# Reordering the hand-over from attention to the branch projection, chunked residual load, and rebalanced work in the norm, embed and group-start phases

A Trainium2 kernel in raw Bass, reviewed for correctness before it was run.

## The reference

~~~python
import math
import jax, jax.numpy as jnp
from jax import lax
import numpy as np
D_MODEL = 2048
BATCH = 1
SEQ = 256
DEPTH = 1
DEC_BATCH = 1
DEC_SEQ = 256
PAST_LEN = 128
HEAD_DIM = 128
NA_HEADS = 8
GQA_Q_HEADS = 8
GQA_KV_HEADS = 2
GRID_W = 64
NA_ROWS_MAX = 8
NA_COLS = 16
NA_QCOL_BLOCK = 16
NA_KCOL_BLOCK = NA_QCOL_BLOCK + NA_COLS
Q_BLOCK = 128
ROPE_THETA = 10000.0
PLE_DIM = 256
D_FF = -(-8 * D_MODEL // (3 * 256)) * 256
RMS_EPS = 1e-6
NEG_INF = -1e30
NA_WIDTH = NA_HEADS * HEAD_DIM
GQA_Q_WIDTH = GQA_Q_HEADS * HEAD_DIM
GQA_KV_WIDTH = GQA_KV_HEADS * HEAD_DIM
IN_COLS = 3 * NA_WIDTH + GQA_Q_WIDTH + 2 * GQA_KV_WIDTH + 2 * D_MODEL
kernel_name = "hybrid_natten_gqa_sandwich_encoder"
def rmsnorm(x, g):
    xf = x.astype(jnp.float32)
    y = xf * lax.rsqrt(jnp.mean(xf * xf, axis=-1, keepdims=True) + RMS_EPS)
    return (y * g.astype(jnp.float32)).astype(x.dtype)
def neighbourhood_attention(q, k, v, rpb):
    B, S, H, Dh = q.shape
    rows = S // GRID_W
    kh = min(NA_ROWS_MAX, rows)
    n_cb = GRID_W // NA_QCOL_BLOCK
    scale = 1.0 / math.sqrt(Dh)
    qc = np.arange(GRID_W).reshape(n_cb, NA_QCOL_BLOCK)
    cs = np.clip(qc - NA_COLS // 2, 0, GRID_W - NA_COLS)
    kc0 = np.clip(np.arange(n_cb) * NA_QCOL_BLOCK - NA_COLS // 2, 0, GRID_W - NA_KCOL_BLOCK)
    kc = kc0[:, None] + np.arange(NA_KCOL_BLOCK)
    col_ok = (kc[:, None, :] >= cs[..., None]) & (kc[:, None, :] < cs[..., None] + NA_COLS)
    dc_idx = np.clip(kc[:, None, :] - qc[..., None], -(NA_COLS - 1), NA_COLS - 1) + NA_COLS - 1
    col_bias = rpb.astype(jnp.float32)[:, :, dc_idx]
    col_ok = jnp.asarray(col_ok)[None, None, :, :, None, :]
    qg = q.reshape(B, rows, n_cb, NA_QCOL_BLOCK, H, Dh)
    kg = k.reshape(B, rows, GRID_W, H, Dh)[:, :, kc]
    vg = v.reshape(B, rows, GRID_W, H, Dh)[:, :, kc]
    def row_step(r):
        rs = jnp.clip(r - kh // 2, 0, rows - kh)
        q_r = lax.dynamic_index_in_dim(qg, r, axis=1, keepdims=False)
        k_r = lax.dynamic_slice_in_dim(kg, rs, kh, axis=1)
        v_r = lax.dynamic_slice_in_dim(vg, rs, kh, axis=1)
        s = jnp.einsum('bjqhd,bijkhd->bhjqik', q_r, k_r,
                       preferred_element_type=jnp.float32) * scale
        dr_idx = rs + jnp.arange(kh) - r + NA_ROWS_MAX - 1
        bias = jnp.take(col_bias, dr_idx, axis=1).transpose(0, 2, 3, 1, 4)
        s = jnp.where(col_ok, s + bias[None], NEG_INF)
        pr = jax.nn.softmax(s, axis=(-2, -1))
        return jnp.einsum('bhjqik,bijkhd->bjqhd', pr.astype(v.dtype), v_r)
    out = lax.map(row_step, jnp.arange(rows))
    return out.transpose(1, 0, 2, 3, 4, 5).reshape(B, S, H * Dh)
def axial_rope(x):
    S = x.shape[1]
    t = jnp.arange(S)
    half = x.shape[-1] // 2
    inv_freq = ROPE_THETA ** (-jnp.arange(0, half, 2, dtype=jnp.float32) / half)
    xf = x.astype(jnp.float32)
    def rot(xs, pos):
        ang = pos.astype(jnp.float32)[:, None] * inv_freq[None, :]
        cos = jnp.concatenate([jnp.cos(ang), jnp.cos(ang)], axis=-1)[None, :, None, :]
        sin = jnp.concatenate([jnp.sin(ang), jnp.sin(ang)], axis=-1)[None, :, None, :]
        x1, x2 = jnp.split(xs, 2, axis=-1)
        return xs * cos + jnp.concatenate([-x2, x1], axis=-1) * sin
    y = jnp.concatenate([rot(xf[..., :half], t // GRID_W), rot(xf[..., half:], t % GRID_W)], axis=-1)
    return y.astype(x.dtype)
def gqa_attention(q, k, v):
    B, S, Hq, Dh = q.shape
    Hkv = k.shape[2]
    G = Hq // Hkv
    nb = S // Q_BLOCK
    scale = 1.0 / math.sqrt(Dh)
    qb = q.reshape(B, nb, Q_BLOCK, Hkv, G, Dh).transpose(1, 0, 2, 3, 4, 5)
    def block(q_blk):
        s = jnp.einsum('bqhgd,bkhd->bhgqk', q_blk, k, preferred_element_type=jnp.float32) * scale
        pr = jax.nn.softmax(s, axis=-1)
        return jnp.einsum('bhgqk,bkhd->bqhgd', pr.astype(v.dtype), v)
    o = lax.map(block, qb)
    return o.transpose(1, 0, 2, 3, 4, 5).reshape(B, S, Hq * Dh)
def encoder_layer(h, p_l, g_pre_mix, w_in, rpb, g_q, g_k, w_branch_a, w_branch_b, w_out,
                  g_post_mix, g_pre_ffn, w_ffn_in, w_ffn_out, g_post_ffn, w_ple, w_ple_gate, g_ple):
    B, S, _ = h.shape
    xn = rmsnorm(h, g_pre_mix)
    proj = xn @ w_in
    offs = np.cumsum([NA_WIDTH, NA_WIDTH, NA_WIDTH, GQA_Q_WIDTH, GQA_KV_WIDTH, GQA_KV_WIDTH, D_MODEL])
    qa, ka, va, qb, kb, vb, gate_a, gate_b = jnp.split(proj, offs, axis=-1)
    qa = qa.reshape(B, S, NA_HEADS, HEAD_DIM)
    ka = ka.reshape(B, S, NA_HEADS, HEAD_DIM)
    va = va.reshape(B, S, NA_HEADS, HEAD_DIM)
    qb = axial_rope(rmsnorm(qb.reshape(B, S, GQA_Q_HEADS, HEAD_DIM), g_q))
    kb = axial_rope(rmsnorm(kb.reshape(B, S, GQA_KV_HEADS, HEAD_DIM), g_k))
    vb = vb.reshape(B, S, GQA_KV_HEADS, HEAD_DIM)
    ya = neighbourhood_attention(qa, ka, va, rpb) @ w_branch_a
    yb = gqa_attention(qb, kb, vb) @ w_branch_b
    mix = (jax.nn.sigmoid(gate_a) * ya + jax.nn.sigmoid(gate_b) * yb) @ w_out
    h = h + rmsnorm(mix, g_post_mix)
    gu = rmsnorm(h, g_pre_ffn) @ w_ffn_in
    g, u = jnp.split(gu, 2, axis=-1)
    h = h + rmsnorm((jax.nn.silu(g) * u) @ w_ffn_out, g_post_ffn)
    e = p_l @ w_ple
    h = h + rmsnorm(jax.nn.sigmoid(h @ w_ple_gate) * e, g_ple)
    return h
def setup_inputs(seed: int = 0) -> dict:
    key = jax.random.key(seed)
    ks = jax.random.split(key, 24)
    f32 = jnp.float32
    def w(k, shape, fan_in):
        return jax.random.normal(k, shape, f32) * fan_in ** -0.5
    def gain(k, shape):
        return 1.0 + 0.1 * jax.random.normal(k, shape, f32)
    return {
        "x_prompt": jax.random.normal(ks[0], (BATCH, SEQ, D_MODEL), f32),
        "x_sample": jax.random.normal(ks[1], (DEC_BATCH, DEC_SEQ, D_MODEL), f32),
        "p_prompt": jax.random.normal(ks[2], (DEPTH, BATCH, SEQ, PLE_DIM), f32),
        "p_sample": jax.random.normal(ks[3], (DEPTH, DEC_BATCH, DEC_SEQ, PLE_DIM), f32),
        "g_pre_mix": gain(ks[4], (DEPTH, D_MODEL)),
        "w_in": w(ks[5], (DEPTH, D_MODEL, IN_COLS), D_MODEL),
        "rpb": 0.1 * jax.random.normal(ks[6], (DEPTH, NA_HEADS, 2 * NA_ROWS_MAX - 1, 2 * NA_COLS - 1), f32),
        "g_q": gain(ks[7], (DEPTH, HEAD_DIM)),
        "g_k": gain(ks[8], (DEPTH, HEAD_DIM)),
        "w_branch_a": w(ks[9], (DEPTH, NA_WIDTH, D_MODEL), NA_WIDTH),
        "w_branch_b": w(ks[10], (DEPTH, GQA_Q_WIDTH, D_MODEL), GQA_Q_WIDTH),
        "w_out": w(ks[11], (DEPTH, D_MODEL, D_MODEL), D_MODEL),
        "g_post_mix": gain(ks[12], (DEPTH, D_MODEL)),
        "g_pre_ffn": gain(ks[13], (DEPTH, D_MODEL)),
        "w_ffn_in": w(ks[14], (DEPTH, D_MODEL, 2 * D_FF), D_MODEL),
        "w_ffn_out": w(ks[15], (DEPTH, D_FF, D_MODEL), D_FF),
        "g_post_ffn": gain(ks[16], (DEPTH, D_MODEL)),
        "w_ple": w(ks[17], (DEPTH, PLE_DIM, D_MODEL), PLE_DIM),
        "w_ple_gate": w(ks[18], (DEPTH, D_MODEL, D_MODEL), D_MODEL),
        "g_ple": gain(ks[19], (DEPTH, D_MODEL)),
    }
def reference(x_prompt, x_sample, p_prompt, p_sample, g_pre_mix, w_in, rpb, g_q, g_k,
              w_branch_a, w_branch_b, w_out, g_post_mix, g_pre_ffn, w_ffn_in, w_ffn_out,
              g_post_ffn, w_ple, w_ple_gate, g_ple):
    h_p = x_prompt
    h_s = x_sample
    for i in range(DEPTH):
        lw = (g_pre_mix[i], w_in[i], rpb[i], g_q[i], g_k[i], w_branch_a[i], w_branch_b[i], w_out[i],
              g_post_mix[i], g_pre_ffn[i], w_ffn_in[i], w_ffn_out[i], g_post_ffn[i],
              w_ple[i], w_ple_gate[i], g_ple[i])
        h_p = encoder_layer(h_p, p_prompt[i], *lw)
        h_s = encoder_layer(h_s, p_sample[i], *lw)
    y_prompt = h_p
    y_sample = h_s
    return (y_prompt, y_sample)
_drawn_inputs = setup_inputs
def setup_inputs(seed=0):
    import zlib
    import numpy as np
    out = dict(_drawn_inputs(seed))
    spreads = {}
    factors = {}
    for name, (base, spread) in spreads.items():
        noise = np.random.default_rng([zlib.crc32(name.encode()), seed]).standard_normal(out[name].shape)
        drawn = base * np.exp(spread * noise) if base else spread * noise
        out[name] = __import__('jax').numpy.asarray(drawn.astype(out[name].dtype))
    for name, factor in factors.items():
        out[name] = (out[name] * factor).astype(out[name].dtype)
    return out
~~~

## The kernel before

This version passed the check below.

Parts that the change does not touch are left out, as marked.

~~~python
from contextlib import ExitStack
import numpy as np
import concourse.bass as bass
from concourse import mybir
F32 = mybir.dt.float32
F32R = mybir.dt.float32r
ALU = mybir.AluOpType
ACT = mybir.ActivationFunctionType
AX_X = mybir.AxisListType.X
P = 128
T = 512
GROUPS = 2
S = T // GROUPS
TT = T // P
D = 2048
KT = D // P
DH = 128
HEADS = 8
KV = 2
PER_KV = HEADS // KV
GRID = 64
NA_COLS = 16
NA_ROWS_MAX = 8
DF = 5632
FT = DF // P
CH = 4
CHUNKS = FT // CH
PLE = 256
EPS = 1e-6
SCALE = DH ** -0.5
NEG = -1e30
HALF = 8
PADC = 128
E_ROWS = 6
C_QA, C_KA, C_VA = 0, HEADS * DH, 2 * HEADS * DH
C_QB = 3 * HEADS * DH
C_KB = C_QB + HEADS * DH
C_VB = C_KB + KV * DH
C_GA = C_VB + KV * DH
C_GB = C_GA + D
HEAD_UNITS = 8
GROUP_UNITS = 2 + PER_KV * HEAD_UNITS
N_BRANCH = KV * GROUP_UNITS
N_OUT = N_BRANCH + KT
N_EMBED_A = N_OUT + KT
N_FFN = N_EMBED_A + 1
IN_UNITS, OUT_UNITS = 2 * CH, KT // 4
CHUNK_UNITS = IN_UNITS + OUT_UNITS
N_EMBED_B = N_FFN + CHUNKS * CHUNK_UNITS
N_PLE = N_EMBED_B + 1
N_END = N_PLE + KT
NORM_MIX = 1 + KV * (1 + PER_KV)
NORM_FFN_IN = NORM_MIX + 1
NORM_FFN = NORM_MIX + 2
NORM_PLE = NORM_MIX + 3
G_PRE, G_POST, G_FFN, G_PFFN, G_PLE = range(5)
B_SCORE, B_PT, B_NORM, B_MISC = 2, 4, 6, 7
IN_BANKS = (4, 5, 6, 7, 0, 1, 2, 3)
OUT_BANKS = (4, 0, 4, 0)
EMBED_A_BANKS = ((2, 3, 7, 0), (1, 2, 3, 7))
EMBED_B_BANKS = ((4, 5, 6, 7), (1, 2, 3, 4))
SCALED_BY_DVE = (0, 8)
Y_BY_POOL = (1, 4, 7, 10, 13)
Y_BY_DVE = tuple(k for k in range(KT) if k not in Y_BY_POOL)
SCALED_BY_POOL = tuple(k for k in range(KT) if k not in SCALED_BY_DVE)
PLE_BANKS = (6, 7)
LAG = 5
X_SQ_BY_ACT = 12
X_PARTS = ((0, 1), (1, 4), (4, 8), (8, 12), (12, 16))
SPLIT_AFTER = (7, 12)
BIAS_PARTS = HEADS * E_ROWS * GRID // T
def shape_constants():
    half = DH // 2
    inv = (np.float32(10000.0) ** (-np.arange(0, half, 2, dtype=np.float32) / np.float32(half))).astype(np.float32)
    t = np.arange(T) % S
    ang = np.zeros((P, T), np.float32)
    for d in range(DH):
        pos = (t // GRID if d < half else t % GRID).astype(np.float32)
        ang[d] = pos * inv[d % (half // 2)]
# ... lines 80 to 95 left out
def build(nc, xT, pT, gains, gains_qk, w_in, rpb, w_branch_a, w_branch_b, w_out, w_ffn_in, w_ffn_out,
          w_ple, w_ple_gate, rope_cos, rope_sin, rope_rot, flip, col_mask, ident, yT):
    ctx = ExitStack()
    with ctx:
        KB = 1024
        R_X = 16512
        R_Q = R_X + 64 * KB
        R_O = R_Q + 64 * KB
        R_W = R_O + 32 * KB
        R_S = R_W + 40 * KB
# ... lines 106 to 176 left out
        bank = ctx.enter_context(nc.psum_tensor("bank", [P, 8, T], F32))
        gate_dram = nc.dram_tensor("gate_dram", [KT, 2, P, T], F32, kind="Internal")
        embed_dram = nc.dram_tensor("embed_dram", [8, P, T], F32, kind="Internal")
        pad_dram = nc.dram_tensor("pad_dram", [HEADS * (2 * NA_ROWS_MAX - 1), PADC], F32, kind="Internal")
        def sem(name):
            return ctx.enter_context(nc.semaphore(name))
# ... lines 183 to 300 left out
        def _(sp):
            def fetch(n, half, src, shape=None):
                sp.wait_ge(lo_ready, 2 * n + half + 1)
                dst = w_raw[:, half] if shape is None else w_raw[:, half].rearrange("p s c -> p (s c)").rearrange(
                    "p (k c) -> p k c", k=shape)
                sp.dma_start(dst, src).then_inc(raw_landed[half], 16)
            def fetch_tall(n, view, col):
                for half in range(2):
                    fetch(n, half, view[:, half * HALF:(half + 1) * HALF, bass.ds(col, P)])
            for i, (first, end) in enumerate(X_PARTS):
                sp.dma_start(x_f[:, first:end], x_v[:, first:end]).then_inc(x_landed[i], 16)
                if i == 0:
                    fetch_tall(0, w_in_v, C_KB)
            sp.dma_start(ident_t[:], ident).then_inc(ident_landed, 16)
            sp.dma_start(mask_t[:], col_mask).then_inc(mask_landed, 16)
            sp.dma_start(flip_t[:], flip).then_inc(mask_landed, 16)
            sp.dma_start(cos_t[:], rope_cos).then_inc(const_landed, 16)
            sp.dma_start(sin_t[:], rope_sin).then_inc(const_landed, 16)
            sp.dma_start(rot_f[:], rope_rot).then_inc(const_landed, 16)
            for j in range(KV):
                n0 = j * GROUP_UNITS
# ... lines 322 to 338 left out
            for slot in range(2):
                sp.wait_ge(gate_stored[slot], 16 * KT)
            sp.wait_ge(head_lo_ready, KT)
            for slot in range(2):
                sp.dma_start(gate_in[:, slot], gate_dram.ap()[slot].rearrange("g p t -> p g t")).then_inc(
                    gate_landed[slot], 16)
            with sp.Fori(1, KT // 2) as i:
                for slot in range(2):
                    n = i * 2 + (N_BRANCH + slot)
                    fetch(n, 0, wa_v[:, :, bass.ds(i * 2 * P + slot * P, P)])
                    fetch(n, 1, wb_v[:, :, bass.ds(i * 2 * P + slot * P, P)])
                    sp.wait_ge(unit_read, n)
                    sp.dma_start(gate_in[:, slot], gate_dram.ap()[bass.ds(i * 2 + slot, 1)].rearrange(
                        "m g p t -> p (m g) t")).then_inc(gate_landed[slot], 16)
            for m in range(2):
                fetch_tall(N_OUT + m, wo_v, m * P)
            sp.wait_ge(mix_lo_ready, KT)
            sp.dma_start(p_f[:], p_v).then_inc(p_landed, 16)
            sp.dma_start(resid[:], x_v).then_inc(resid_landed, 16)
            with sp.Fori(1, KT // 2) as i:
                for m in range(2):
                    fetch_tall(i * 2 + (N_OUT + m), wo_v, i * 2 * P + m * P)
            def fetch_embed(n, first):
                for half in range(2):
                    fetch(n, half, wp_v[:, :, (first + 4 * half) * P:(first + 4 * half + 4) * P], 2)
            def fetch_in(n, f):
                for i in range(CH):
                    fetch_tall(n + 2 * i, wi_v, f * P + i * P)
                    fetch_tall(n + 2 * i + 1, wi_v, f * P + (DF + i * P))
            def fetch_out(n, f):
                for u in range(OUT_UNITS):
                    for half in range(2):
# ... lines 371 to 379 left out
            for m in range(2):
                fetch_tall(N_PLE + m, wg_v, m * P)
            sp.wait_ge(resid_ready, KT + 8)
            sp.dma_start(sums[:, 0:8], embed_dram.ap().rearrange("m p t -> p m t")).then_inc(embed_landed, 16)
            with sp.Fori(1, KT // 2) as i:
                for m in range(2):
                    fetch_tall(i * 2 + (N_PLE + m), wg_v, i * 2 * P + m * P)
            for k in range(KT):
                if k in Y_BY_POOL:
                    sp.wait_ge(y_ready_p, Y_BY_POOL.index(k) + 1)
                else:
                    sp.wait_ge(y_ready_v, Y_BY_DVE.index(k) + 1)
                sp.dma_start(y_v[:, k], resid[:, k]).then_inc(y_stored, 16)
            sp.wait_ge(y_stored, 16 * KT)
        @block.gpsimd
        def _(pool):
# ... lines 396 to 433 left out
        def _(act):
# ... lines 435 to 468 left out
            for h in range(HEADS):
                for rl in range(2):
                    first = (h * rows + NA_ROWS_MAX - 1 - 2 - rl) * PADC
                    act.dma_start(bias_flipped[rl * GRID:(rl + 1) * GRID, h],
                                  bass.AP(pad_dram, first, [[1, GRID], [PADC, E_ROWS], [1, GRID]])).then_inc(
                                      table_landed, 16)
            act.wait_ge(const_landed, 48)
            nc.scalar.copy(rot_t[:], rot_f[:]).then_inc(rot_ready, 1)
            def head_norm_inputs(n, g):
                act.wait_ge(unit_read, n + 2)
# ... lines 479 to 487 left out
            def evacuate_pT(ready, value, done):
                act.wait_ge(ready, value)
                for g in range(GROUPS):
                    nc.scalar.copy(probs_T_hi[:, g].rearrange("p a b -> p (a b)"), bank[:, B_PT + g]).then_inc(done, 1)
            def store_gate(n, slot, m, which):
                act.wait_ge(unit_read, n + 2)
                act.dma_start(gate_dram.ap()[bass.ds(m, 1), which].rearrange("m p t -> p (m t)"),
                              gate_out[:, slot]).then_inc(gate_stored[slot], 16)
            scores = bank[:, B_SCORE:B_SCORE + 2].rearrange("p g (q s) -> p (g q) s", q=2)
            def head(j, r, last):
# ... lines 498 to 508 left out
                next_hi(n + 4, 0)
                store_gate(n + 4, 0, r * 2 + 2 * j * PER_KV, 0)
                act.wait_ge(va_turned, hd + 1)
                nc.scalar.copy(va_tok_hi[:].rearrange("p a b -> p (a b)"), bank[:, B_NORM]).then_inc(va_hi_ready, 1)
                next_hi(n + 5, 1)
                store_gate(n + 5, 1, r * 2 + (2 * j * PER_KV + 1), 0)
                evacuate_pT(turned_a, hd + 1, pT_hi_a)
                next_hi(n + 6, 0)
                store_gate(n + 6, 0, r * 2 + 2 * j * PER_KV, 1)
                act.wait_ge(unit_done, n + 8)
                store_gate(n + 7, 1, r * 2 + (2 * j * PER_KV + 1), 1)
                if not last:
                    next_hi(n + 7, 1)
            for j in range(KV):
                n0 = j * GROUP_UNITS
                next_hi(n0, 0)
                head_norm_inputs(n0, 1)
                next_hi(n0 + 1, 1)
                act.wait_ge(vb_turned, j + 1)
                nc.scalar.copy(vb_tok_hi[:].rearrange("p a b -> p (a b)"), bank[:, B_PT]).then_inc(vb_hi_ready, 1)
                rolled = PER_KV - (j == KV - 1)
                with act.Fori(0, rolled) as r:
                    head(j, r, False)
            head(KV - 1, PER_KV - 1, True)
            act.wait_ge(head_a_read, HEADS)
            for k in range(KT):
                nc.scalar.copy(head_hi[:, k], head_f[:, k]).then_inc(head_hi_ready, 1)
                if k in SPLIT_AFTER:
                    split_hi(N_BRANCH + 1, 1, SPLIT_AFTER.index(k))
            with act.Fori(0, KT // 2) as i:
                for slot in range(2):
                    n = i * 2 + (N_BRANCH + slot)
                    act.wait_ge(gate_landed[slot], i * 16 + 16)
                    nc.scalar.activation(gate_in[:, slot], gate_in[:, slot], ACT.Sigmoid).then_inc(gates_open, 1)
                    next_hi(n, slot)
                    act.wait_ge(mixed, i * 2 + (slot + 1))
                    nc.scalar.copy(act_hi[:, bass.ds(i * 2 + slot, 1)], mix_a[:].rearrange(
                        "p (a t) -> p a t", a=1)).then_inc(mix_hi_ready, 1)
            def square_and_gain(count, slot, starts, tile, gain):
                act.wait_ge(sq_added, count + starts)
                nc.scalar.activation(sq[:, slot:slot + 1], tile, ACT.Square).then_inc(sq_ready, 1)
                act.wait_ge(sq_ready, count + 1)
                nc.scalar.activation(tile, tile, ACT.Identity, scale=gain).then_inc(gained, 1)
            def out_tile(n, m, par):
                act.wait_ge(unit_read, n + 2)
                square_and_gain(m, par, 1, sums[:, bass.ds(m, 1)], g_t[:, G_POST, bass.ds(m, 1)])
                next_hi(n, par)
            with act.Fori(0, KT // 2 - 1) as i:
                for m in range(2):
                    out_tile(i * 2 + (N_OUT + m), i * 2 + m, m)
            act.wait_ge(p_landed, 16)
            nc.scalar.copy(p_hi[:], p_f[:]).then_inc(p_hi_ready, 1)
            for m in range(KT - 2, KT):
                out_tile(N_OUT + m, m, m % 2)
            def embed_part(first, count, banks):
                for i in range(count):
                    nc.scalar.copy(embed[:, first + i], bank[:, banks[i]]).then_inc(embed_read, 1)
            act.wait_ge(embed_half, 1)
            embed_part(0, 4, EMBED_A_BANKS[0])
            for k in range(KT):
                act.wait_ge(resid_ready, k + 1)
                nc.scalar.activation(act_hi[:, k], resid[:, k], ACT.Identity,
                                     scale=g_t[:, G_FFN, k:k + 1]).then_inc(resid_hi_ready, 1)
                if k >= 2:
                    act.wait_ge(h_sq_summed, k - 1)
                nc.scalar.activation(sq[:, k % 2], resid[:, k], ACT.Square).then_inc(h_sq_ready, 1)
                if k == 8:
                    act.wait_ge(unit_done, N_EMBED_A + 1)
# ... lines 577 to 580 left out
            act.dma_start(embed_dram.ap().rearrange("m p t -> p m t"), embed[:]).then_inc(embed_stored, 16)
            def ffn_in(n, f, first=False):
                for i in range(CH):
                    par = (N_FFN + 2 * i) % 2
# ... lines 585 to 591 left out
                    act.wait_ge(hid_ready, f + i + 1)
                    nc.scalar.copy(hid_hi[:, i], sq[:, 0]).then_inc(hid_hi_ready, 1)
                    split_hi(n + 2 * i + 3, 1 - par, 1)
            def ffn_out(n):
                for u in range(OUT_UNITS):
                    next_hi(n + u, (N_FFN + u) % 2)
            ffn_in(N_FFN, 0, True)
            with act.Fori(1, CHUNKS) as c:
                n = c * CHUNK_UNITS + (N_FFN - OUT_UNITS)
                ffn_out(n)
                ffn_in(n + OUT_UNITS, c * CH)
            for u in range(OUT_UNITS):
                n = N_EMBED_B - OUT_UNITS + u
                next_hi(n, n % 2)
                act.wait_ge(unit_read, n + 1)
                for i in range(4):
                    k = 4 * u + i
                    square_and_gain(KT + k, k % 2, 1, sums[:, k:k + 1], g_t[:, G_PFFN, k:k + 1])
            act.wait_ge(embed_half, 2)
            embed_part(0, 4, EMBED_B_BANKS[0])
            for k in range(KT):
                act.wait_ge(resid_ready, KT + k + 1)
                nc.scalar.copy(act_hi[:, k], resid[:, k]).then_inc(resid_hi_ready, 1)
                if k == 3:
                    act.wait_ge(unit_done, N_EMBED_B + 1)
                    split_hi(N_EMBED_B + 2, (N_EMBED_B + 2) % 2, 0)
                    embed_part(4, 4, EMBED_B_BANKS[1])
                if k == 6:
                    split_hi(N_EMBED_B + 2, (N_EMBED_B + 2) % 2, 1)
            def ple_tile(n, m, par, slot, more=True):
                act.wait_ge(unit_done, n + 1)
                nc.scalar.activation(tmp[:, 0], bank[:, PLE_BANKS[slot]], ACT.Sigmoid).then_inc(ple_sig, 1)
                if more:
                    next_hi(n, par)
                act.wait_ge(ple_ready, m + 1)
                square_and_gain(m + 2 * KT, slot, 3, sums[:, bass.ds(m, 1)], g_t[:, G_PLE, bass.ds(m, 1)])
            with act.Fori(0, KT // 2 - 1) as i:
                for m in range(2):
                    ple_tile(i * 2 + (N_PLE + m), i * 2 + m, (N_PLE + m) % 2, m)
# ... lines 631 to 633 left out
        def _(dve):
            def split_lo(n, par, half):
                dve.wait_ge(hi_ready, 2 * n + half + 1)
                nc.vector.tensor_tensor(w_lo[:, 2 * par + half], w_raw[:, half],
                                        w_hi[:, 2 * par + half].bitcast(F32), ALU.subtract).then_inc(lo_ready, 1)
            def next_lo(n, par):
                for half in range(2):
                    split_lo(n + 2, par, half)
            def mean_square(q, width, src_bank):
                dve.wait_ge(norm_summed, q + 1)
                nc.vector.tensor_scalar(var[:], bank[:, src_bank, 0:TT], 1.0 / width, EPS, ALU.mult,
                                        ALU.add).then_inc(norm_var, 1)
            def diagonal(q, first=False):
                dve.wait_ge(norm_root, q + 1)
                if not first:
# ... lines 649 to 658 left out
            def x_lo(k):
                dve.wait_ge(x_hi_ready, k + 1)
                nc.vector.scalar_tensor_tensor(act_lo[:, k], x_f[:, k], g_t[:, G_PRE, k:k + 1],
                                               act_hi[:, k].bitcast(F32), ALU.mult, ALU.subtract).then_inc(x_lo_ready, 1)
            split_lo(0, 0, 0)
            for k in range(KT):
# ... lines 665 to 681 left out
            split_lo(2, 0, 0)
            def bias_parts(first, end):
                dve.wait_ge(mask_landed, 32)
                for i in range(first, end):
# ... lines 686 to 698 left out
            def low_part(e, g):
                dve.wait_ge(qk_hi_ready, e + 1)
                nc.vector.scalar_tensor_tensor(qk_lo[:], qk_raw[:], gqk_t[:, g:g + 1], qk_hi[:].bitcast(F32),
                                               ALU.mult, ALU.subtract).then_inc(qk_lo_ready, 1)
            def rope(e, q, g, dst):
                mean_square(q, DH, B_NORM)
# ... lines 705 to 714 left out
            def low_of_bank(hi_sem, value, lo, hi, b, done):
                dve.wait_ge(hi_sem, value)
                nc.vector.tensor_tensor(lo.rearrange("p a b -> p (a b)"), bank[:, b],
                                        hi.bitcast(F32).rearrange("p a b -> p (a b)"), ALU.subtract).then_inc(done, 1)
            def low_pT(hi_sem, hd, done):
                for g in range(GROUPS):
                    low_of_bank(hi_sem, hd * 2 + (g + 1), probs_T_lo[:, g], probs_T_hi[:, g], B_PT + g, done)
            def normalise(exp_sem, value, which, inv_sem, done):
                dve.wait_ge(exp_sem, value * TT)
                nc.vector.reciprocal(inv_p[:, which], psum_p[:, which]).then_inc(inv_sem, 1)
                dve.wait_ge(inv_sem, value)
                for t in range(TT):
                    nc.vector.tensor_scalar(probs[:, t], probs[:, t], inv_p[:, which, t:t + 1], None,
                                            ALU.mult).then_inc(done, 1)
            scores = bank[:, B_SCORE:B_SCORE + 2].rearrange("p g (q s) -> p (g q) s", q=2)
            def head(j, r, last):
                n0 = j * GROUP_UNITS
                e0 = j * (PER_KV + 1)
                n = r * HEAD_UNITS + (n0 + 2)
                hd = r + j * PER_KV
                evacuate(n, 0, qk_raw[:])
                next_lo(n, 0)
                low_part(r + (e0 + 1), 0)
                evacuate(n + 1, 1, ka_f[:])
# ... lines 739 to 767 left out
                dve.wait_ge(head_b, hd + 1)
                nc.vector.tensor_copy(head_f[:, bass.ds(hd + HEADS, 1)], bank[:, B_MISC:B_MISC + 1]).then_inc(head_b_read, 1)
                evacuate(n + 5, 1, gate_out[:, 1])
                next_lo(n + 5, 1)
                low_pT(pT_hi_a, hd, pT_lo_a)
                dve.wait_ge(gate_stored[0], hd * 32 + 16)
                evacuate(n + 6, 0, gate_out[:, 0])
                next_lo(n + 6, 0)
                dve.wait_ge(head_a, hd + 1)
                nc.vector.tensor_copy(head_f[:, bass.ds(hd, 1)], bank[:, B_MISC:B_MISC + 1]).then_inc(head_a_read, 1)
                dve.wait_ge(gate_stored[1], hd * 32 + 16)
                evacuate(n + 7, 1, gate_out[:, 1])
                if not last:
                    next_lo(n + 7, 1)
                    for slot in range(2):
                        dve.wait_ge(gate_stored[slot], hd * 32 + 32)
            for j in range(KV):
                n0 = j * GROUP_UNITS
                e0 = j * (PER_KV + 1)
                evacuate(n0, 0, qk_raw[:])
                if j == 0:
                    bias_parts(1, 4)
                    dve.wait_ge(const_landed, 48)
                else:
                    next_lo(n0, 0)
                low_part(e0, 1)
                rope(e0, e0 + 1, 1, k_rope)
                evacuate(n0 + 1, 1, vb_f[:])
                next_lo(n0 + 1, 1)
                if j == 0:
                    bias_parts(4, BIAS_PARTS)
                low_of_bank(vb_hi_ready, j + 1, vb_tok_lo[:], vb_tok_hi[:], B_PT, vb_lo_ready)
                rolled = PER_KV - (j == KV - 1)
                with dve.Fori(0, rolled) as r:
                    head(j, r, False)
            head(KV - 1, PER_KV - 1, True)
            for k in range(KT):
                dve.wait_ge(head_hi_ready, k + 1)
                if k == KT - 2:
                    dve.wait_ge(gate_stored[0], 16 * KT)
                    dve.wait_ge(gate_stored[1], 16 * KT)
                nc.vector.tensor_tensor(head_lo[:, k], head_f[:, k], head_hi[:, k].bitcast(F32),
                                        ALU.subtract).then_inc(head_lo_ready, 1)
                if k in SPLIT_AFTER:
                    split_lo(N_BRANCH + 1, 1, SPLIT_AFTER.index(k))
            with dve.Fori(0, KT // 2) as i:
                for slot in range(2):
                    n = i * 2 + (N_BRANCH + slot)
                    m = i * 2 + slot
                    dve.wait_ge(unit_done, n + 1)
                    dve.wait_ge(gates_open, m + 1)
                    nc.vector.tensor_tensor(mix_a[:], bank[:, 2 * slot], gate_in[:, slot, 0], ALU.mult)
                    nc.vector.tensor_tensor(mix_b[:], bank[:, 2 * slot + 1], gate_in[:, slot, 1], ALU.mult).then_inc(unit_read, 1)
                    dve.wait_ge(unit_read, n + 2)
# ... lines 822 to 824 left out
                    nc.vector.tensor_tensor(act_lo[:, bass.ds(m, 1)], mix_a[:].rearrange("p (a t) -> p a t", a=1),
                                            act_hi[:, bass.ds(m, 1)].bitcast(F32), ALU.subtract).then_inc(mix_lo_ready, 1)
                    dve.wait_ge(mix_lo_ready, m + 1)
            def add_square(count, slot, starts):
                dve.wait_ge(sq_ready, count + 1)
                dve.wait_ge(sq_added, count + starts)
                nc.vector.tensor_tensor(sq_sum[:], sq_sum[:], sq[:, slot], ALU.add).then_inc(sq_added, 1)
            def out_tile(n, m, par, more=True):
                dve.wait_ge(unit_done, n + 1)
                nc.vector.tensor_copy(sums[:, bass.ds(m, 1)], bank[:, par:par + 1]).then_inc(unit_read, 1)
                if more:
                    next_lo(n, par)
# ... lines 837 to 840 left out
            dve.wait_ge(p_hi_ready, 1)
            nc.vector.tensor_tensor(p_lo[:], p_f[:], p_hi[:].bitcast(F32), ALU.subtract).then_inc(p_lo_ready, 1)
            out_tile(N_OUT + KT - 2, KT - 2, 0)
            out_tile(N_OUT + KT - 1, KT - 1, 1, False)
# ... lines 845 to 848 left out
            def residual(which, norm, norm_bank, gain_out, filler, splits):
# ... lines 850 to 854 left out
                def scale(k):
                    dve.wait_ge(gained, which * KT + k + 1)
                    nc.vector.tensor_tensor(sums[:, k], sums[:, k], rstd[:], ALU.mult).then_inc(scaled_v, 1)
                def low(k):
                    dve.wait_ge(resid_hi_ready, which * KT + k + 1)
                    if gain_out is None:
                        nc.vector.tensor_tensor(act_lo[:, k], resid[:, k], act_hi[:, k].bitcast(F32),
                                                ALU.subtract).then_inc(resid_lo_ready, 1)
                    else:
                        nc.vector.scalar_tensor_tensor(act_lo[:, k], resid[:, k], g_t[:, gain_out, k:k + 1],
                                                       act_hi[:, k].bitcast(F32), ALU.mult,
                                                       ALU.subtract).then_inc(resid_lo_ready, 1)
                scale(SCALED_BY_DVE[0])
                for k in range(KT):
                    if k in SCALED_BY_DVE:
                        dve.wait_ge(scaled_v, which * len(SCALED_BY_DVE) + SCALED_BY_DVE.index(k) + 1)
                    else:
                        dve.wait_ge(scaled_p, which * len(SCALED_BY_POOL) + SCALED_BY_POOL.index(k) + 1)
                    nc.vector.tensor_tensor(resid[:, k], resid[:, k], sums[:, k], ALU.add).then_inc(resid_ready, 1)
                    if k + 1 in SCALED_BY_DVE:
                        scale(k + 1)
                    if k:
                        low(k - 1)
                    if k == splits[0]:
                        split_lo(filler + 1, par, 1)
                    if k == splits[1]:
                        split_lo(filler + 2, 1 - par, 0)
                    if k == splits[2]:
                        split_lo(filler + 2, 1 - par, 1)
                low(KT - 1)
                if splits[2] == KT:
                    split_lo(filler + 2, 1 - par, 1)
            dve.wait_ge(resid_landed, 16)
            residual(0, NORM_MIX, B_NORM, G_FFN, N_EMBED_A, (3, 12, KT))
            mean_square(NORM_FFN_IN, D, B_NORM)
            diagonal(NORM_FFN_IN)
            keep_rstd(NORM_FFN_IN, B_NORM, 3)
            def ffn_in(n, f):
                for i in range(CH):
                    par = (N_FFN + 2 * i) % 2
                    b = IN_BANKS[2 * i]
                    dve.wait_ge(unit_done, n + 2 * i + 1)
# ... lines 897 to 907 left out
                    nc.vector.tensor_tensor(hid_lo[:, i], sq[:, 0], hid_hi[:, i].bitcast(F32),
                                            ALU.subtract).then_inc(hid_lo_ready, 1)
                    split_lo(n + 2 * i + 3, 1 - par, 1)
            def ffn_out(n, last):
                for u in range(OUT_UNITS):
                    dve.wait_ge(unit_done, n + u + 1)
# ... lines 914 to 933 left out
            dve.wait_ge(embed_read, 16)
            def ple_tile(n, m, par, slot, emb, more=True):
                dve.wait_ge(ple_sig, m + 1)
                nc.vector.tensor_tensor(sums[:, bass.ds(m, 1)], tmp[:, 0:1], emb, ALU.mult).then_inc(ple_ready, 1)
                if more:
                    next_lo(n, par)
# ... lines 940 to 961 left out
        def _(pe):
# ... lines 963 to 988 left out
            def spread(q, b):
                pe.wait_ge(norm_diag, q + 1)
                nc.tensor.matmul(bank[:, b], ones[:], diag[:].rearrange("p a b -> p (a b)"), start=True,
                                 stop=True).then_inc(norm_spread, 1)
            def turn_values(src, b, done):
                for t in range(TT):
                    last = nc.tensor.transpose(bank[:, b, t * P:(t + 1) * P], src[:, t * P:(t + 1) * P], ident_t[:])
                last.then_inc(done, 1)
            def turn_probs(done):
                for g in range(GROUPS):
                    for kc in range(2):
                        for qi in range(2):
                            last = nc.tensor.transpose(bank[:, B_PT + g, kc * S + qi * P:kc * S + (qi + 1) * P],
                                                       probs[:, 2 * g + qi, kc * P:(kc + 1) * P], ident_t[:])
                last.then_inc(done, 1)
            def score(q, k, done):
                for g in range(GROUPS):
                    for qi in range(2):
                        t = 2 * g + qi
                        last = nc.tensor.matmul(bank[:, B_SCORE + g, qi * S:(qi + 1) * S], q[:, t * P:(t + 1) * P],
                                                k[:, g * S:(g + 1) * S], start=True, stop=True)
                last.then_inc(done, 1)
            def values(v_hi, v_lo, done):
                for g in range(GROUPS):
                    out = bank[:, B_MISC, g * S:(g + 1) * S]
                    for kc in range(2):
# ... lines 1015 to 1017 left out
                        last = nc.tensor.matmul(out, v_lo[:, t], probs_T_hi[:, g, kc], start=False, stop=kc == 1)
                last.then_inc(done, 1)
            def sum_and_rotate(e):
                pe.wait_ge(qk_sq_ready, e + 1)
                sum_tokens(qk_sq, B_NORM)
                pe.wait_ge(qk_lo_ready, e + 1)
                nc.tensor.matmul(bank[:, B_MISC], rot_t[:], qk_hi[:], start=True, stop=False)
                nc.tensor.matmul(bank[:, B_MISC], rot_t[:], qk_lo[:], start=False, stop=True).then_inc(qk_rotated, 1)
            def flip_bias(first, end):
                flat = bias_flipped[:].rearrange("p h e c -> p (h e c)")
                for i in range(first, end):
                    nc.tensor.matmul(bank[:, B_SCORE + i % 4], flip_t[:], flat[:, i * T:(i + 1) * T], start=True,
                                     stop=True).then_inc(flipped, 1)
            def sum_x():
                pe.wait_ge(ones_set, 2)
                pe.wait_ge(x_sq_added, 5)
                sum_tokens(sq_sum, B_NORM)
            def turn_group_values(j):
                pe.wait_ge(unit_read, j * GROUP_UNITS + 3)
                turn_values(vb_f, B_PT, vb_turned)
            def head(j, r, first=False):
                n0 = j * GROUP_UNITS
                e0 = j * (PER_KV + 1)
                n = r * HEAD_UNITS + (n0 + 2)
                hd = r + j * PER_KV
                if first:
                    unit(n, 0, tall(0), hooks={5: lambda: sum_and_rotate(e0), 13: lambda: spread(e0 + 1, B_NORM)})
                    pe.wait_ge(bias_read, 4)
                    flip_bias(5, BIAS_PARTS)
                    turn_group_values(j)
                else:
                    unit(n, 0, tall(0))
                unit(n + 1, 1, tall(1))
                sum_and_rotate(r + (e0 + 1))
                unit(n + 2, 0, tall(0), hooks={HALF: lambda: spread(r + (e0 + 2), B_NORM)})
                pe.wait_ge(rope_done, r + (e0 + 2))
                score(q_rope, k_rope, score_b)
                unit(n + 3, 1, tall(1))
                pe.wait_ge(probs_b, hd * TT + TT)
                turn_probs(turned_b)
                pe.wait_ge(unit_read, n + 4)
                score(qa_f, ka_f, score_a)
# ... lines 1060 to 1074 left out
            for j in range(KV):
                n0 = j * GROUP_UNITS
                e0 = j * (PER_KV + 1)
                if j == 0:
                    unit(0, 0, tall(0), gate=lambda k: pe.wait_ge(x_lo_ready, k + 1), free=False)
                    unit(1, 1, tall(1), free=False)
                    sum_x()
                    pe.wait_ge(table_landed, 16 * 2 * HEADS)
                    pe.wait_ge(mask_landed, 32)
                    flip_bias(0, 4)
                    spread(0, B_NORM)
                    pe.wait_ge(bias_read, 1)
                    flip_bias(4, 5)
                    pe.wait_ge(rot_ready, 1)
                    head(0, 0, True)
                else:
                    unit(n0, 0, tall(0))
                    unit(n0 + 1, 1, tall(1), hooks={HALF: lambda: sum_and_rotate(e0)})
                    spread(e0 + 1, B_NORM)
                    turn_group_values(j)
                with pe.Fori(1 if j == 0 else 0, PER_KV) as r:
                    head(j, r)
            def branch(slot):
                return [(2 * slot + k // HEADS, head_hi[:, k], head_lo[:, k], k % HEADS == 0,
                         k % HEADS == HEADS - 1) for k in range(KT)]
            unit(N_BRANCH, 0, branch(0), gate=lambda k: pe.wait_ge(head_lo_ready, k + 1))
            unit(N_BRANCH + 1, 1, branch(1))
            with pe.Fori(1, KT // 2) as i:
                for slot in range(2):
                    unit(i * 2 + (N_BRANCH + slot), slot, branch(slot))
# ... lines 1105 to 1109 left out
            def embed_unit(n, banks, squares, norm, b, sum_at, spread_at, taken):
# ... lines 1111 to 1115 left out
                def gate(idx):
                    if HALF <= idx < HALF + 4 and banks[1][idx - HALF] in banks[0]:
                        pe.wait_ge(embed_read, taken + banks[0].index(banks[1][idx - HALF]) + 1)
                unit(n, n % 2, terms, hooks={sum_at: sums_hook, spread_at: lambda: spread(norm, b)}, gate=gate,
                     free=False, half_sem=embed_half)
# ... lines 1121 to 1123 left out
            def sum_h_square(k):
                pe.wait_ge(h_sq_ready, k + 1)
                for t in range(TT):
                    last = nc.tensor.matmul(bank[:, B_NORM, t:t + 1], sq[:, k % 2, t * P:(t + 1) * P],
                                            ones[:, 0:1], start=k == 0 and t == 0, stop=k == KT - 1,
                                            skip_group_check=True)
                last.then_inc(norm_summed if k == KT - 1 else h_sq_summed, 1)
            pe.wait_ge(rstd_ready, 2)
            unit(N_FFN, N_FFN % 2, tall(IN_BANKS[0]), gate=lambda k: pe.wait_ge(resid_lo_ready, k + 1), free=False,
# ... lines 1133 to 1136 left out
            pe.wait_ge(embed_read, 8)
            def ffn_in(n, first):
                for i in range(first, IN_UNITS):
                    unit(n + i, (N_FFN + i) % 2, tall(IN_BANKS[i]), fillers=1)
# ... lines 1141 to 1180 left out
def kernel(x_prompt, x_sample, p_prompt, p_sample, g_pre_mix, w_in, rpb, g_q, g_k, w_branch_a, w_branch_b,
# ... lines 1182 to 1205 left out
    aps = {name: nc.dram_tensor(name, a.shape, mybir.dt.from_np(a.dtype), kind="ExternalInput").ap()
           for name, a in feeds.items()}
    aps["yT"] = nc.dram_tensor("yT", (D, T), F32, kind="ExternalOutput").ap()
# ... lines 1209 to 1212 left out
~~~

## The change

The change shortens stalls at phase boundaries. In the last head, ACT and DVE split the head outputs into high and low parts while PE still runs the last gate unit, so the branch projection can start sooner, and the weight split returns to the regular `next_hi`/`next_lo` path. The residual input arrives in eight pieces spread over the output projection. PE runs a projection unit before turning the group's values, squares are issued ahead of gains after the FFN, one more scaling goes to Pool, and the last embed evacuation moves off the residual loop.

~~~diff
--- before.py
+++ after.py
@@ -58,17 +58,16 @@
 IN_BANKS = (4, 5, 6, 7, 0, 1, 2, 3)
 OUT_BANKS = (4, 0, 4, 0)
 EMBED_A_BANKS = ((2, 3, 7, 0), (1, 2, 3, 7))
 EMBED_B_BANKS = ((4, 5, 6, 7), (1, 2, 3, 4))
-SCALED_BY_DVE = (0, 8)
+SCALED_BY_DVE = (0,)
 Y_BY_POOL = (1, 4, 7, 10, 13)
 Y_BY_DVE = tuple(k for k in range(KT) if k not in Y_BY_POOL)
 SCALED_BY_POOL = tuple(k for k in range(KT) if k not in SCALED_BY_DVE)
 PLE_BANKS = (6, 7)
 LAG = 5
 X_SQ_BY_ACT = 12
 X_PARTS = ((0, 1), (1, 4), (4, 8), (8, 12), (12, 16))
-SPLIT_AFTER = (7, 12)
 BIAS_PARTS = HEADS * E_ROWS * GRID // T
 def shape_constants():
     half = DH // 2
     inv = (np.float32(10000.0) ** (-np.arange(0, half, 2, dtype=np.float32) / np.float32(half))).astype(np.float32)
@@ -353,12 +352,13 @@
             for m in range(2):
                 fetch_tall(N_OUT + m, wo_v, m * P)
             sp.wait_ge(mix_lo_ready, KT)
             sp.dma_start(p_f[:], p_v).then_inc(p_landed, 16)
-            sp.dma_start(resid[:], x_v).then_inc(resid_landed, 16)
+            sp.dma_start(resid[:, 0:2], x_v[:, 0:2]).then_inc(resid_landed, 16)
             with sp.Fori(1, KT // 2) as i:
                 for m in range(2):
                     fetch_tall(i * 2 + (N_OUT + m), wo_v, i * 2 * P + m * P)
+                sp.dma_start(resid[:, bass.ds(i * 2, 2)], x_v[:, bass.ds(i * 2, 2)]).then_inc(resid_landed, 16)
             def fetch_embed(n, first):
                 for half in range(2):
                     fetch(n, half, wp_v[:, :, (first + 4 * half) * P:(first + 4 * half + 4) * P], 2)
             def fetch_in(n, f):
@@ -514,12 +514,15 @@
                 store_gate(n + 5, 1, r * 2 + (2 * j * PER_KV + 1), 0)
                 evacuate_pT(turned_a, hd + 1, pT_hi_a)
                 next_hi(n + 6, 0)
                 store_gate(n + 6, 0, r * 2 + 2 * j * PER_KV, 1)
+                if last:
+                    act.wait_ge(head_a_read, HEADS)
+                    for k in range(KT):
+                        nc.scalar.copy(head_hi[:, k], head_f[:, k]).then_inc(head_hi_ready, 1)
                 act.wait_ge(unit_done, n + 8)
                 store_gate(n + 7, 1, r * 2 + (2 * j * PER_KV + 1), 1)
-                if not last:
-                    next_hi(n + 7, 1)
+                next_hi(n + 7, 1)
             for j in range(KV):
                 n0 = j * GROUP_UNITS
                 next_hi(n0, 0)
                 head_norm_inputs(n0, 1)
@@ -529,13 +532,8 @@
                 rolled = PER_KV - (j == KV - 1)
                 with act.Fori(0, rolled) as r:
                     head(j, r, False)
             head(KV - 1, PER_KV - 1, True)
-            act.wait_ge(head_a_read, HEADS)
-            for k in range(KT):
-                nc.scalar.copy(head_hi[:, k], head_f[:, k]).then_inc(head_hi_ready, 1)
-                if k in SPLIT_AFTER:
-                    split_hi(N_BRANCH + 1, 1, SPLIT_AFTER.index(k))
             with act.Fori(0, KT // 2) as i:
                 for slot in range(2):
                     n = i * 2 + (N_BRANCH + slot)
                     act.wait_ge(gate_landed[slot], i * 16 + 16)
@@ -543,13 +541,17 @@
                     next_hi(n, slot)
                     act.wait_ge(mixed, i * 2 + (slot + 1))
                     nc.scalar.copy(act_hi[:, bass.ds(i * 2 + slot, 1)], mix_a[:].rearrange(
                         "p (a t) -> p a t", a=1)).then_inc(mix_hi_ready, 1)
-            def square_and_gain(count, slot, starts, tile, gain):
+            def square(count, slot, starts, tile):
                 act.wait_ge(sq_added, count + starts)
                 nc.scalar.activation(sq[:, slot:slot + 1], tile, ACT.Square).then_inc(sq_ready, 1)
+            def give_gain(count, tile, gain):
                 act.wait_ge(sq_ready, count + 1)
                 nc.scalar.activation(tile, tile, ACT.Identity, scale=gain).then_inc(gained, 1)
+            def square_and_gain(count, slot, starts, tile, gain):
+                square(count, slot, starts, tile)
+                give_gain(count, tile, gain)
             def out_tile(n, m, par):
                 act.wait_ge(unit_read, n + 2)
                 square_and_gain(m, par, 1, sums[:, bass.ds(m, 1)], g_t[:, G_POST, bass.ds(m, 1)])
                 next_hi(n, par)
@@ -603,22 +605,23 @@
             for u in range(OUT_UNITS):
                 n = N_EMBED_B - OUT_UNITS + u
                 next_hi(n, n % 2)
                 act.wait_ge(unit_read, n + 1)
-                for i in range(4):
-                    k = 4 * u + i
-                    square_and_gain(KT + k, k % 2, 1, sums[:, k:k + 1], g_t[:, G_PFFN, k:k + 1])
+                for k in range(4 * u, 4 * u + 4):
+                    square(KT + k, k % 2, 1, sums[:, k:k + 1])
+                for k in range(4 * u, 4 * u + 4):
+                    give_gain(KT + k, sums[:, k:k + 1], g_t[:, G_PFFN, k:k + 1])
             act.wait_ge(embed_half, 2)
             embed_part(0, 4, EMBED_B_BANKS[0])
             for k in range(KT):
                 act.wait_ge(resid_ready, KT + k + 1)
                 nc.scalar.copy(act_hi[:, k], resid[:, k]).then_inc(resid_hi_ready, 1)
                 if k == 3:
                     act.wait_ge(unit_done, N_EMBED_B + 1)
                     split_hi(N_EMBED_B + 2, (N_EMBED_B + 2) % 2, 0)
-                    embed_part(4, 4, EMBED_B_BANKS[1])
                 if k == 6:
                     split_hi(N_EMBED_B + 2, (N_EMBED_B + 2) % 2, 1)
+            embed_part(4, 4, EMBED_B_BANKS[1])
             def ple_tile(n, m, par, slot, more=True):
                 act.wait_ge(unit_done, n + 1)
                 nc.scalar.activation(tmp[:, 0], bank[:, PLE_BANKS[slot]], ACT.Sigmoid).then_inc(ple_sig, 1)
                 if more:
@@ -725,8 +728,12 @@
                 dve.wait_ge(inv_sem, value)
                 for t in range(TT):
                     nc.vector.tensor_scalar(probs[:, t], probs[:, t], inv_p[:, which, t:t + 1], None,
                                             ALU.mult).then_inc(done, 1)
+            def head_low(k):
+                dve.wait_ge(head_hi_ready, k + 1)
+                nc.vector.tensor_tensor(head_lo[:, k], head_f[:, k], head_hi[:, k].bitcast(F32),
+                                        ALU.subtract).then_inc(head_lo_ready, 1)
             scores = bank[:, B_SCORE:B_SCORE + 2].rearrange("p g (q s) -> p (g q) s", q=2)
             def head(j, r, last):
                 n0 = j * GROUP_UNITS
                 e0 = j * (PER_KV + 1)
@@ -774,14 +781,19 @@
                 evacuate(n + 6, 0, gate_out[:, 0])
                 next_lo(n + 6, 0)
                 dve.wait_ge(head_a, hd + 1)
                 nc.vector.tensor_copy(head_f[:, bass.ds(hd, 1)], bank[:, B_MISC:B_MISC + 1]).then_inc(head_a_read, 1)
+                if last:
+                    for k in range(KT - 2):
+                        head_low(k)
                 dve.wait_ge(gate_stored[1], hd * 32 + 16)
                 evacuate(n + 7, 1, gate_out[:, 1])
-                if not last:
-                    next_lo(n + 7, 1)
-                    for slot in range(2):
-                        dve.wait_ge(gate_stored[slot], hd * 32 + 32)
+                next_lo(n + 7, 1)
+                for slot in range(2):
+                    dve.wait_ge(gate_stored[slot], hd * 32 + 32)
+                if last:
+                    for k in range(KT - 2, KT):
+                        head_low(k)
             for j in range(KV):
                 n0 = j * GROUP_UNITS
                 e0 = j * (PER_KV + 1)
                 evacuate(n0, 0, qk_raw[:])
@@ -800,17 +812,8 @@
                 rolled = PER_KV - (j == KV - 1)
                 with dve.Fori(0, rolled) as r:
                     head(j, r, False)
             head(KV - 1, PER_KV - 1, True)
-            for k in range(KT):
-                dve.wait_ge(head_hi_ready, k + 1)
-                if k == KT - 2:
-                    dve.wait_ge(gate_stored[0], 16 * KT)
-                    dve.wait_ge(gate_stored[1], 16 * KT)
-                nc.vector.tensor_tensor(head_lo[:, k], head_f[:, k], head_hi[:, k].bitcast(F32),
-                                        ALU.subtract).then_inc(head_lo_ready, 1)
-                if k in SPLIT_AFTER:
-                    split_lo(N_BRANCH + 1, 1, SPLIT_AFTER.index(k))
             with dve.Fori(0, KT // 2) as i:
                 for slot in range(2):
                     n = i * 2 + (N_BRANCH + slot)
                     m = i * 2 + slot
@@ -883,9 +886,9 @@
                         split_lo(filler + 2, 1 - par, 1)
                 low(KT - 1)
                 if splits[2] == KT:
                     split_lo(filler + 2, 1 - par, 1)
-            dve.wait_ge(resid_landed, 16)
+            dve.wait_ge(resid_landed, 16 * KT // 2)
             residual(0, NORM_MIX, B_NORM, G_FFN, N_EMBED_A, (3, 12, KT))
             mean_square(NORM_FFN_IN, D, B_NORM)
             diagonal(NORM_FFN_IN)
             keep_rstd(NORM_FFN_IN, B_NORM, 3)
@@ -1039,15 +1042,16 @@
                 n0 = j * GROUP_UNITS
                 e0 = j * (PER_KV + 1)
                 n = r * HEAD_UNITS + (n0 + 2)
                 hd = r + j * PER_KV
-                if first:
+                if first and j == 0:
                     unit(n, 0, tall(0), hooks={5: lambda: sum_and_rotate(e0), 13: lambda: spread(e0 + 1, B_NORM)})
                     pe.wait_ge(bias_read, 4)
                     flip_bias(5, BIAS_PARTS)
-                    turn_group_values(j)
                 else:
                     unit(n, 0, tall(0))
+                if first:
+                    turn_group_values(j)
                 unit(n + 1, 1, tall(1))
                 sum_and_rotate(r + (e0 + 1))
                 unit(n + 2, 0, tall(0), hooks={HALF: lambda: spread(r + (e0 + 2), B_NORM)})
                 pe.wait_ge(rope_done, r + (e0 + 2))
@@ -1085,15 +1089,14 @@
                     spread(0, B_NORM)
                     pe.wait_ge(bias_read, 1)
                     flip_bias(4, 5)
                     pe.wait_ge(rot_ready, 1)
-                    head(0, 0, True)
                 else:
                     unit(n0, 0, tall(0))
                     unit(n0 + 1, 1, tall(1), hooks={HALF: lambda: sum_and_rotate(e0)})
                     spread(e0 + 1, B_NORM)
-                    turn_group_values(j)
-                with pe.Fori(1 if j == 0 else 0, PER_KV) as r:
+                head(j, 0, True)
+                with pe.Fori(1, PER_KV) as r:
                     head(j, r)
             def branch(slot):
                 return [(2 * slot + k // HEADS, head_hi[:, k], head_lo[:, k], k % HEADS == 0,
                          k % HEADS == HEADS - 1) for k in range(KT)]
~~~

## The check

The check is the build for the chip, then a run in the instruction-level simulator with its race detector on. The run must end, and the outputs must be finite and agree with the reference within bounds. The ways it can end:

A. it passes
B. a data race: two accesses to the same memory (SBUF, PSUM or DRAM) that nothing orders, a PSUM bank conflict among them
C. a semaphore race: a wait that different increments can meet, or an increment or clear that is not ordered with a wait and can change what the wait sees
D. deadlock or hang: instructions wait on each other for ever, whether the build finds the cycle, the simulator stops, or the run times out
E. NaN or inf turns up in an output or on the way
F. wrong values: finite, but they differ from the reference by more than the check allows
G. a read of memory that was never written or still holds another tile's data, or an access out of bounds
H. the build refuses the kernel: no space, an operand or instruction that the hardware rules do not allow, or a check of the builder such as low-precision accumulation
I. the chip stops the program with an error

## The review, before the run

**Hand-over from the last head to the branch units (least trust).** For `j = 1, r = 3`, `n = 60`, so unit `n + 7` is 67 and `N_BRANCH` is 68. Unit 67 is PE's `tall(1)`, which writes bank 1. DVE reads it with `evacuate(n + 7, 1, gate_out[:, 1])`. Unit 68 uses `branch(0)`, whose bank is `2 * slot + k // HEADS`: bank 0 for k = 0..7 and bank 1 for k = 8..15, with start set at k = 8.

Two things could hold PE off bank 1: the `free` wait inside `unit`, and `gate=lambda k: pe.wait_ge(head_lo_ready, k + 1)`.

- The body of `unit` is not shown. `unit_read` stands at n + 2 once unit n is read (`store_gate` and the mix loop wait for that). Two alternating banks, and `fillers=1` after one embed unit that does not count, fit a wait of `unit_read >= n - fillers`, meaning unit n - 2 is read. For unit 68 that covers unit 66 (bank 0), not unit 67 (bank 1).
- Previously every `head_lo` was produced after DVE had finished `head(..., True)`. The first `head_lo_ready` therefore implied that bank 1 was evacuated. Now `for k in range(KT - 2): head_low(k)` stands before `evacuate(n + 7, ...)`. Values 9 to 14 of `head_lo_ready` are reached before DVE's read of bank 1. Only values 15 and 16, from `head_low(14)` and `head_low(15)`, come after it.

PE may therefore issue k = 8..13 into bank 1 with no order against DVE's read of unit 67. The weight waits do not help: both halves of unit 68 come from `next_lo(n + 6, 0)`, which is earlier still. The Trainium skill's PSUM page requires two engines on one bank and quadrant to be kept apart by a semaphore. In time, DVE may well evacuate first, because PE spends eight k steps on bank 0, so the values may come out right. The missing order remains.

**`head_hi`/`head_lo` over attention scratch.** ACT waits `head_a_read >= 8`, which follows the last value matmuls. Unit 67 reads only activations and weights. The old `gate_stored` wait before k = 14 suggests that `gate_out` overlaps `head_lo[14:16]`. The new code keeps that cut: `hd*32+32 = 256 = 16*KT` for both slots, then `head_low(14)` and `head_low(15)`. Safe.

**Deadlock in the last head.** ACT finishes `next_hi(n + 6, 0)` before it waits for `head_a_read`. DVE needs that and `head_a`. The weights of unit 67 were split earlier. `store_gate(n + 7)` waits for DVE's evacuation, which needs ACT's copies, PE's unit 67 and an earlier store of `gate_out` slot 1. No cycle.

**Residual load.** There is one piece plus seven trips, 8 × 16 = 128, and DVE waits `16 * KT // 2 = 128`, the full total. The pieces are disjoint and all follow `mix_lo_ready >= KT`. Safe.

**Group start on PE.** Units `n0+2` and `n0+3` get weights from `next_hi(n0, 0)` and `next_hi(n0+1, 1)`, both before ACT waits `vb_turned`. Turning the values after unit `n0+2` blocks nobody. The trip count is one call plus `Fori(1, 4)`, so four heads. `B_PT` is rewritten only after `probs_b`, which follows DVE's low part.

**Squares then gains.** Each `square` still waits on `sq_added`. `give_gain` waits on `sq_ready` before overwriting `sums[k]`. The order of `gained` is unchanged. Safe.

**`SCALED_BY_DVE = (0,)`.** Both wait formulas use tuple lengths. `sums[:, 0:8]` is reloaded only after `resid_ready >= KT + 8`. Safe if Pool iterates the tuple.

**Embed evacuation moved.** Banks 1 to 4 stay untouched by `PLE_BANKS` (6, 7). DVE waits `embed_read >= 16`. The ACT loop needs nothing from the PLE units. Safe.

**Shapes and numerics.** Same operations and dtypes; nothing new is read unwritten.

Chances: A 0.17, B 0.71, C 0.02, D 0.04, E 0.01, F 0.03, G 0.01, H 0.01, I 0.00.
Forecast: B

## The result

The version failed with a data race.

~~~text
PsumBankConflict: PSUM bank conflict (core 0): PE WRITE(bank) and the earlier DVE READ(bank) both use PSUM bank 1, partitions 0-31, and nothing orders them: the earlier instruction is DVE instruction #525 and engine PE is only synchronized with DVE instructions through #519. Two engines may not access one 2048-byte PSUM bank within the same 32-partition quadrant at the same time, reads included and whether or not their bytes overlap (here partitions 0-127 on DVE and 0-127 on PE): the bank is one single-ported RAM per partition and the hardware does not arbitrate. On trn2 the NEFF runs to completion and NRT reports TRAINIUM_NC_ERROR_TYPE_PSUM_COLLISION (NRT_EXEC_COMPLETED_WITH_ERR, code 1004), a colliding read can return corrupted data and a colliding Activation or DVE write is mostly dropped; measured for every pairing of a PE write, an Activation read or write and a DVE read or write in one block, clean across quadrants and across banks. Order the two with a semaphore wait, or put them on different banks. (neuron-cc's scheduler fences such pairs, in a pass concourse does not run; Tile serializes the accesses to each PSUM bank.)
Prior Instruction I-3079 : DVE TensorTensor wait:S[unit_done]>=68 out=[dt.float32@gate_out_78_set+512:[[1024, 128], [1, 512]]] in=[dt.float32@bank_set+512:[[4096, 128], [1, 512]], dt.float32@rstd_105_set:[[512, 128], [1, 512]]] op=AluOpType.mult  update:S[unit_read]++1
Current Instruction I-6405 :  PE Matmult wait:S[head_lo_ready]>=9 out=[dt.float32@bank_set+512:[[4096, 128], [1, 512]]] in=[dt.float32r@head_hi_83_set+4096:[[8192, 128], [1, 512]], dt.float32r@w_hi_101_set+1024:[[4096, 128], [1, 128]]] start_tensor_calc=True stop_tensor_calc=False tile_size=(128, 128) tile_position=(0, 0) 
~~~

## The repair

A later version passed the same check. Against the failing version:

~~~diff
--- before.py
+++ after.py
@@ -1094,19 +1094,23 @@
                     unit(n0, 0, tall(0))
                     unit(n0 + 1, 1, tall(1), hooks={HALF: lambda: sum_and_rotate(e0)})
                     spread(e0 + 1, B_NORM)
                 head(j, 0, True)
                 with pe.Fori(1, PER_KV) as r:
                     head(j, r)
             def branch(slot):
                 return [(2 * slot + k // HEADS, head_hi[:, k], head_lo[:, k], k % HEADS == 0,
                          k % HEADS == HEADS - 1) for k in range(KT)]
-            unit(N_BRANCH, 0, branch(0), gate=lambda k: pe.wait_ge(head_lo_ready, k + 1))
+            def first_branch(k):
+                pe.wait_ge(head_lo_ready, k + 1)
+                if k == HEADS:
+                    pe.wait_ge(unit_read, N_BRANCH + 1)
+            unit(N_BRANCH, 0, branch(0), gate=first_branch)
             unit(N_BRANCH + 1, 1, branch(1))
             with pe.Fori(1, KT // 2) as i:
                 for slot in range(2):
                     unit(i * 2 + (N_BRANCH + slot), slot, branch(slot))
             unit(N_OUT, 0, tall(0), gate=lambda k: pe.wait_ge(mix_lo_ready, k + 1))
             unit(N_OUT + 1, 1, tall(1))
             with pe.Fori(1, KT // 2) as i:
                 for m in range(2):
                     unit(i * 2 + (N_OUT + m), m, tall(m))
~~~

## Why

**The fault.** The change splits fourteen of the sixteen head outputs on DVE earlier. Inside `head(..., last)` the lines `for k in range(KT - 2): head_low(k)` now stand before `evacuate(n + 7, 1, gate_out[:, 1])`. PE's branch gate, `pe.wait_ge(head_lo_ready, k + 1)`, was left as it was.

For the last head, j = 1 and r = 3. `GROUP_UNITS` is 2 + 4 × 8 = 34, so n = 3 × 8 + 36 = 60. The last gate unit is n + 7 = 67, and `N_BRANCH` is 68. Unit 67 is `par` 1 and lies in bank 1. Its reader is the prior instruction in the message: it waits `unit_done` >= 68, reads `bank_set+512` and writes `gate_out` at +512, which is slot 1.

Unit 68 uses `branch(0)`, with bank `2 * slot + k // HEADS`. Steps k = 0..7 write bank 0, and k = 8 starts bank 1. The current instruction matches k = 8: it waits `head_lo_ready` >= 9, reads `head_hi` at +4096 = 8 × 512 and the weights at +1024 = 8 × 128, and writes `bank_set+512`.

The ninth increment of `head_lo_ready` comes from `head_low(8)`. The instruction numbers agree with the code order. If the evacuation is DVE #525 and `head_low(9)` to `head_low(13)` are #520 to #524, then `head_low(8)` is #519, exactly the point through which PE is synchronized. PE therefore knows nothing about #525 when it overwrites bank 1.

Before the change every `head_lo` split followed the whole of `head(KV - 1, PER_KV - 1, True)`. The first increment of `head_lo_ready` then implied that unit 67 had been read. That order was a side effect of code placement, and the move removed it. Bank 0 did not suffer, because `evacuate(n + 6, 0, gate_out[:, 0])` still precedes the first `head_low`. Steps k = 14 and 15 were covered too, since their splits come after the evacuation.

**The repair.** The lines that matter are `if k == HEADS:` and `pe.wait_ge(unit_read, N_BRANCH + 1)`. Other waits show that `unit_read` stands at n + 2 once unit n is read: `store_gate` waits `unit_read, n + 2` for its unit, and so does the mix loop for the unit it has just read. For unit 67 that is 69, which is `N_BRANCH + 1`. The increment sits on the DVE read itself (`update:S[unit_read]++1`), so the wait orders that read before the first write to bank 1.

This cures the fault rather than silencing the check. It keeps the earlier start as well, since steps 0 to 7 may still run on bank 0 before the evacuation. It adds no cycle: the evacuation needs unit 67, which PE issues before unit 68, an earlier store of `gate_out` slot 1 and, in DVE's program order, the splits placed before it, which wait for ACT's copies. None of these waits for unit 68.

Turning the `lambda` into `first_branch` is only form, and its first line repeats the old wait. No other part of the change was touched, and the later version passed, so the check had no objection to the rest.

**Not settled.** The wait inside `unit` is not printed. The message shows only that it did not reach DVE #525. Whether the two accesses would have overlapped in time, or the values come out wrong, is not shown.

## On a chip

Yes, it could do harm: the Trainium skill's page "PSUM — Partial Sum Buffer" says that a PE write and a VectorE read on one bank and quadrant at the same time are not arbitrated, raise a collision error and can return wrong data to the reader. By the code, a PE that ran ahead would also overwrite the last gate tile before it was read. Whether the two would in fact meet on a chip depends on timing that no run here shows.

## The review in hindsight

The review was right in letter and in place. The deciding step was to ask what the first values of `head_lo_ready` had implied before the change, and then to count which ones still did: "Values 9 to 14 of `head_lo_ready` are reached before DVE's read of bank 1." Together with the bank formula `2 * slot + k // HEADS`, that gives k = 8 as the first unordered write, which is the instruction the tool named.

The wait inside `unit` was inferred from `fillers=1` and the n + 2 counts rather than read. It was marked as inferred, and the message agrees that no wait there reached the evacuation. No real flaw bears on the result.

## What to carry to other kernels

When a producer's work is moved ahead of other work on the same engine, list what each of its semaphore counts used to imply about the instructions it has now passed. A consumer may have relied on that order for a buffer the semaphore does not name, here a PSUM bank still to be evacuated. For every unit that writes more than one bank, check each bank's last readers separately, and where no other wait covers a reader, wait on that reader's own increment before the first step that writes the bank.
